# A change to a kernel

A Trainium2 kernel in raw Bass. Each change is traced through the code before it is run; then its result is given, and at the end why.

## The inputs

From the reference program:

~~~python
D_MODEL = 1024
BATCH = 1
SEQ = 512
DEPTH = 1
CHUNK = 64
Q_BLOCK = 128
FOX_HEADS = D_MODEL // 128
FOX_HD = 64
FOX_W = FOX_HEADS * FOX_HD
ML_HEADS = 4
ML_HD = D_MODEL // 8
ML_W = ML_HEADS * ML_HD
CONV_K = 4
N_MEM = 256
X_HEADS = 4
X_HD = D_MODEL // X_HEADS
D_FF = 4 * D_MODEL
N_BRANCH = 2
EPS = 1e-6
SPLIT_SIZES = (FOX_W, FOX_W, FOX_W, FOX_HEADS,
               2 * ML_W, ML_W, ML_W, ML_HEADS, ML_HEADS,
               N_BRANCH * D_MODEL)
IN_WIDTH = sum(SPLIT_SIZES)
SPLIT_POINTS = tuple(int(s) for s in np.cumsum(SPLIT_SIZES)[:-1])
kernel_name = "hybrid_fox_mlstm_gated_trunk"
_drawn_inputs = setup_inputs
def setup_inputs(seed: int = 0) -> dict:
    key = jax.random.key(seed)
    ks = jax.random.split(key, 32)
    f32 = jnp.float32
    def nrm(k, shape, fan_in):
        return jax.random.normal(k, shape, f32) * (fan_in ** -0.5)
    def gain(k, shape):
        return 1.0 + 0.02 * jax.random.normal(k, shape, f32)
    return {
        "x": jax.random.normal(ks[0], (BATCH, SEQ, D_MODEL), f32),
        "mem": jax.random.normal(ks[1], (BATCH, N_MEM, D_MODEL), f32),
        "norm_mix": gain(ks[2], (DEPTH, D_MODEL)),
        "norm_xattn": gain(ks[3], (DEPTH, D_MODEL)),
        "norm_mem": gain(ks[4], (DEPTH, D_MODEL)),
        "norm_mlp": gain(ks[5], (DEPTH, D_MODEL)),
        "w_in": nrm(ks[6], (DEPTH, D_MODEL, IN_WIDTH), D_MODEL),
        "b_fox_f": jax.random.uniform(ks[7], (DEPTH, FOX_HEADS), f32, 2.0, 5.0),
        "b_mlstm_i": 0.1 * jax.random.normal(ks[8], (DEPTH, ML_HEADS), f32),
        "b_mlstm_f": jax.random.uniform(ks[9], (DEPTH, ML_HEADS), f32, 3.0, 6.0),
        "b_gate": 0.01 * jax.random.normal(ks[10], (DEPTH, N_BRANCH * D_MODEL), f32),
        "conv_w": nrm(ks[11], (DEPTH, CONV_K, 2 * ML_W), CONV_K),
        "conv_b": 0.01 * jax.random.normal(ks[12], (DEPTH, 2 * ML_W), f32),
        "mlstm_norm": gain(ks[13], (DEPTH, ML_W)),
        "w_up_fox": nrm(ks[14], (DEPTH, FOX_W, D_MODEL), FOX_W),
        "w_up_mlstm": nrm(ks[15], (DEPTH, ML_W, D_MODEL), ML_W),
        "w_mix_out": nrm(ks[16], (DEPTH, D_MODEL, D_MODEL), D_MODEL),
        "w_xq": nrm(ks[17], (DEPTH, D_MODEL, D_MODEL), D_MODEL),
        "w_xkv": nrm(ks[18], (DEPTH, D_MODEL, 2 * D_MODEL), D_MODEL),
        "w_xo": nrm(ks[19], (DEPTH, D_MODEL, D_MODEL), D_MODEL),
        "w_mlp_in": nrm(ks[20], (DEPTH, D_MODEL, D_FF), D_MODEL),
        "w_mlp_out": nrm(ks[21], (DEPTH, D_FF, D_MODEL), D_FF),
        "norm_final": gain(ks[22], (D_MODEL,)),
    }
def setup_inputs(seed=0):
    import zlib
    import numpy as np
    out = dict(_drawn_inputs(seed))
    spreads = {}
    factors = {'norm_mix': 4.647,
     'norm_xattn': 8.0,
     'norm_mem': 8.0,
     'norm_mlp': 9.179,
     'b_mlstm_i': 64.0,
     'b_gate': 8.0,
     'conv_b': 24.327,
     'mlstm_norm': 8.0,
     'norm_final': 22.46}
    for name, (base, spread) in spreads.items():
        noise = np.random.default_rng([zlib.crc32(name.encode()), seed]).standard_normal(out[name].shape)
        drawn = base * np.exp(spread * noise) if base else spread * noise
        out[name] = __import__('jax').numpy.asarray(drawn.astype(out[name].dtype))
    for name, factor in factors.items():
        out[name] = (out[name] * factor).astype(out[name].dtype)
    return out
~~~

## The kernel

This version passes the check below. Parts that the changes do not touch are left out, as marked.

~~~python
from contextlib import ExitStack
import concourse.bass as bass
from concourse import mybir
F32 = mybir.dt.float32
F32R = mybir.dt.float32r
BF16 = mybir.dt.bfloat16
I32 = mybir.dt.int32
ALU = mybir.AluOpType
ACT = mybir.ActivationFunctionType
AX_X = mybir.AxisListType.X
P = 128
TOK = 512
NT = TOK // P
DM = 1024
KT = DM // P
FF = 4 * DM
MEM = 256
FOX_HEADS, FOX_HD = 8, 64
ML_HEADS, ML_HD = 4, 128
X_HEADS, X_HD = 4, 256
HALF_W = 512
CONV_K = 4
EPS = 1e-6
HIDE = -1e30
C_FQ, C_FK, C_FV, C_FF = 0, 512, 1024, 1536
C_MQ, C_MK, C_MV, C_MO, C_MI, C_GF, C_GM = 1544, 2056, 2568, 3080, 3592, 3600, 4624
RING = 12
LOT = 4
STAGES = 2
HEAD_AHEAD = 3
N_FOX = FOX_HEADS * NT
N_ML = ML_HEADS * NT
N_X = X_HEADS * NT
ML0, X0 = N_FOX, N_FOX + N_ML
KB = 1024
def make_units():
    u = [
        ("fox_v", "w_in", 0, KT, C_FV, NT),
        ("fox_q", "w_in", 0, KT, C_FQ, 4),
        ("fox_k", "w_in", 0, KT, C_FK, 4),
        ("conv_q", "w_in", 0, KT, C_MQ, 4),
        ("conv_k", "w_in", 0, KT, C_MK, 4),
        ("ml_v", "w_in", 0, KT, C_MV, NT),
        ("ml_o", "w_in", 0, KT, C_MO, 4),
        ("gate_fox0", "w_in", 0, KT, C_GF, 4),
        ("gate_ml0", "w_in", 0, KT, C_GM, 4),
        ("gate_fox1", "w_in", 0, KT, C_GF + HALF_W, 4),
        ("up_fox0", "w_up_fox", 0, 4, 0, 4),
        ("up_ml0", "w_up_mlstm", 0, 4, 0, 4),
        ("gate_ml1", "w_in", 0, KT, C_GM + HALF_W, 4),
        ("up_fox1", "w_up_fox", 0, 4, HALF_W, 4),
        ("up_ml1", "w_up_mlstm", 0, 4, HALF_W, 4),
        ("mix0", "w_mix_out", 0, KT, 0, NT),
# ... lines 54 to 71 left out
UNITS = make_units()
UNIT = {u[0]: n for n, u in enumerate(UNITS)}
SLAB0 = [sum(u[3] for u in UNITS[:n]) for n in range(len(UNITS) + 1)]
GROUP0 = [sum(u[5] for u in UNITS[:n]) for n in range(len(UNITS) + 1)]
def make_halves():
    halves = []
    for n, u in enumerate(UNITS):
        cs, groups = range(u[3] // 4), range(u[5])
        if u[0] == "mlp_in0":
            halves += [(n, j, c, 0, TOK - P) for j in (0, 1) for c in cs]
            halves += [(n, j, c, TOK - P, TOK) for j in (0, 1) for c in cs]
            groups = groups[2:]
        width = MEM if u[0].startswith("mem_k") else TOK
        halves += [(n, j, c, 0, width) for j in groups for c in cs]
    return halves
HALVES = make_halves()
HALF_AT = {h[:3]: i for i, h in enumerate(HALVES)}
FIRST_HALF = {h[0]: i for i, h in reversed(list(enumerate(HALVES)))}
def group_end(n, j):
    return HALF_AT[(n, j, UNITS[n][3] // 4 - 1)] + 1
def kind(n):
    return UNITS[n][0].rstrip("0123456789")
def order(n):
    return int(UNITS[n][0][len(kind(n)):] or 0)
def by_tokens(n):
    return kind(n) in ("fox_v", "ml_v", "mix", "mem_v", "x_out", "mlp_out")
def free_after(pair):
    s = 2 * pair + 1 - RING
    if s < 0:
        return -1
    n = max(i for i in range(len(UNITS)) if SLAB0[i] <= s)
    return HALF_AT[(n, UNITS[n][5] - 1, (s - SLAB0[n]) // 4)]
def make_steps():
    steps = []
    at = {}
    def before(h, *what):
        at.setdefault(h, ([], []))[0].extend(what)
    def after(h, *what):
        at.setdefault(h, ([], []))[1].extend(what)
    def first(name):
        return FIRST_HALF[UNIT[name]]
    steps += [("norm", 0), ("split_weights", 0), ("norm_turn", 0), ("norm_split", 0), ("split_weights", 1),
              ("norm", 1), ("split_weights", 2), ("split_weights", 3)]
    after(1, ("norm_turn", 1), ("norm_split", 1), ("norm", 2))
    after(2, ("norm_turn", 2), ("norm_split", 2), ("norm", 3))
    after(4, ("norm_turn", 3), ("norm_split", 3), ("split_weights", 4), ("split_weights", 5))
    before(first("fox_q") + 2, ("parameters", 0))
    before(first("fox_q") + 6, ("gates", 0))
    after(first("fox_q") + 6, ("gate_rows", 0))
    before(first("fox_k"), ("gate_turn", 0))
    before(first("conv_q") - 4, ("decay", 0))
    h0 = first("conv_q")
    place = [h0 + t + (2 if t >= ML0 else 0) for t in range(X0)]
    for t in range(X0):
        before(place[t] + 4, ("values", t))
    for t in range(X0):
        before(place[t] + 2, ("turn", t))
    for t in range(X0):
        if t == 0:
            before(place[t], ("head_split", 0))
        before(place[t], ("scores", t))
        after(place[t], ("probs", t))
    for t in range(X0):
        after(place[t] + 2, ("turned", t))
    for h in range(1, FOX_HEADS):
        after(place[NT * h] - HEAD_AHEAD, ("head_split", h))
    for c in range(KT):
        g = group_end(UNIT["conv_q" if c < 4 else "conv_k"], c % 4) - 1
        after(g + 1, ("conv_tanh", c))
        after(g + 2, ("conv_silu", c))
    for t in range(2 * NT - 1, ML0, 2 * NT):
        after(place[t] + 4, ("fox_split", t // (2 * NT)))
    for h in range(ML_HEADS):
        w = place[ML0 + NT * h + NT - 1] + 4
        after(w, ("ml_quotient", h))
        after(w + 1, ("ml_squares", h))
        after(w + 2, ("ml_norm", h))
        before(w + 4, ("ml_turn", h))
        after(w + 4, ("ml_split", h))
    before(first("up_ml0"), ("load_residual", 0))
    for m in range(4):
        after(first("up_fox1") + m, ("merge_split", m))
    for m in range(4, KT):
        after(first("up_ml1") + m - 4, ("merge_split", m))
    h = first("mix0")
    for i in range(MEM // P):
        after(h + 2 * i + 2, ("norm", NT + i))
        after(h + 2 * i + 4, ("norm_turn", NT + i), ("norm_split", NT + i))
    for unit, n0, last in (("mix1", NT + 2, 5), ("x_out1", 2 * NT + 2, 3)):
        n = UNIT[unit]
        for i in range(NT):
            g = group_end(n, i) - 1
            after(g, ("norm", n0 + i))
            after(g + (2 if i < NT - 1 else last), ("norm_turn", n0 + i), ("norm_split", n0 + i))
    n = UNIT[f"mlp_out{2 * FF // DM - 1}"]
    for i in range(NT):
        after(group_end(n, i) - 1, ("norm", 3 * NT + 2 + i), ("store", i))
    hx = first("x_q1")
    for t in range(N_X):
        w = hx + t if t < N_X // 2 else hx + N_X // 2 + 5 * (t - N_X // 2) // 8
        before(w + 1, ("turn", X0 + t))
        after(w + 1, ("turned", X0 + t))
        before(w, ("scores", X0 + t))
        after(w, ("probs", X0 + t))
    for h, w in enumerate((first("mem_v1"), first("mem_v1") + 1, first("x_out0"), first("x_out0"))):
        before(w, ("x_values", h))
        after(w, ("x_split", h))
    pairs = {}
    for pair in range(RING // 2, SLAB0[-1] // 2):
        f = free_after(pair)
        n = max(i for i in range(len(UNITS)) if SLAB0[i] <= 2 * pair)
        need = FIRST_HALF[n] + (2 * pair - SLAB0[n]) // 4
        pairs.setdefault(max(f, min(f + 1 + pair % 2, need - 2)), []).append(pair)
    for i, (n, j, c, *_) in enumerate(HALVES):
        b, a = at.pop(i, ([], []))
        steps += b + [("half", i)]
        steps += [("split_weights", p) for p in pairs.get(i, []) if p % 4 >= 2]
        soon = [x for x in a if x[0] in ("probs", "turned", "conv_tanh", "conv_silu", "split_weights")]
        steps += soon
        if c == UNITS[n][3] // 4 - 1 and HALF_AT[(n, j, c)] == i:
            steps.append(("take", GROUP0[n] + j))
        steps += [x for x in a if x not in soon]
        steps += [("split_weights", p) for p in pairs.get(i, []) if p % 4 < 2]
    assert not at, at
    return steps
def trunk(nc, x, mem, norm_mix, norm_xattn, norm_mem, norm_mlp, w_in, b_fox_f, b_mlstm_i, b_mlstm_f,
# ... lines 198 to 202 left out
    with ExitStack() as ctx:
        def sem(name):
            return ctx.enter_context(nc.semaphore(name))
        def sb(name, shape, dt=F32):
            return ctx.enter_context(nc.sbuf_tensor(name, shape, dt))
# ... lines 208 to 239 left out
        def at(name, kb, shape, dt=F32):
            return nc.alloc_sbuf_tensor_at(name, shape, dt, offset=a0 + int(kb * KB))
        A1 = 96
        act1_hi, act1_lo = at("act1_hi", A1, [P, KT, TOK], F32R), at("act1_lo", A1 + 16, [P, KT, TOK], F32R)
        fox_q, fox_k, fox_v = (at(n, 8 * i, [P, 4, TOK]) for i, n in enumerate(("fox_q", "fox_k", "fox_v")))
        ml_q, ml_k, ml_v = (at(n, 24 + 8 * i, [P, 4, TOK]) for i, n in enumerate(("ml_q", "ml_k", "ml_v")))
        yf_hi, yf_lo = at("yf_hi", 0, [P, 4, TOK], F32R), at("yf_lo", 8, [P, 4, TOK], F32R)
# ... lines 247 to 257 left out
        gate_f = at("gate_f", 70.5, [P, KT, TOK])
        q_pair, k_pair = at("q_pair", 70.5, [P, 2, TOK], F32R), at("k_pair", 74.5, [P, 2, TOK], F32R)
        k_low = at("k_low", 78.5, [P, 2, TOK], F32R)
        ml_th = at("ml_th", 86.5, [P, 4, TOK])
        w16 = at("w16", 94.5, [P, KT, 16])
        w16_hi, w16_lo = at("w16_hi", 95, [P, KT, 16], F32R), at("w16_lo", 95.5, [P, KT, 16], F32R)
        upto = at("upto", 84, [P, P])
        beyond = at("beyond", 84.5, [P, P])
        minus1 = at("minus1", 85, [P, P])
        ones = at("ones", 85.5, [P, P])
        x_tok = at("x_tok", 24, [P, NT, DM])
        scaled = at("scaled", 72, [P, 2, DM])
        row_a = at("row_a", 80, [P, DM])
        row_b = at("row_b", 92, [P, DM])
        act2_hi, act2_lo = at("act2_hi", 0, [P, KT, TOK], F32R), at("act2_lo", 16, [P, KT, TOK], F32R)
        mem_k = at("mem_k", 32, [P, KT, MEM])
        h_tok = at("h_tok", 40, [P, NT, DM])
        mem_hi, mem_lo = at("mem_hi", 56, [P, KT, MEM], F32R), at("mem_lo", 64, [P, KT, MEM], F32R)
        mem_v = at("mem_v", 84, [P, MEM // P, DM])
        mem_tok = at("mem_tok", 86.5, [P, MEM // P, DM])
        x_prob = at("x_prob", 72, [P, 2, MEM])
        x_q = at("x_q", A1, [P, KT, TOK])
        x_prob_t = at("x_prob_t", A1 + 16, [P, X_HEADS, MEM // P, TOK])
        relu = at("relu", 56, [P, 2, TOK])
        relu2 = at("relu2", 60, [P, 2, TOK])
        result = at("result", 72, [P, 2, DM])
        bank = [ctx.enter_context(nc.psum_tensor(f"bank{i}", [P, 512], F32)) for i in range(8)]
        s_x = sem("s_x")
        s_xt = [sem(f"s_x{i}") for i in range(NT)]
        s_small = sem("s_small")
        s_const = sem("s_const")
        s_mem = sem("s_mem")
        s_residual = sem("s_residual")
        s_row_x, s_row_a, s_row_b = sem("s_row_x"), sem("s_row_a"), sem("s_row_b")
        s_param, s_pturned = sem("s_param"), sem("s_pturned")
        s_lot = [sem(f"s_lot{i}") for i in range(STAGES)]
        s_high = sem("s_high")
        s_low = sem("s_low")
        s_half = sem("s_half")
        s_taken = [sem("s_taken0"), sem("s_taken1")]
        s_squares, s_scaled, s_nturn = sem("s_squares"), sem("s_scaled"), sem("s_nturn")
        s_nhigh, s_nlow = sem("s_nhigh"), sem("s_nlow")
        s_w16h, s_w16 = sem("s_w16h"), sem("s_w16")
        s_grows, s_gturn = sem("s_grows"), sem("s_gturn")
        s_gate = sem("s_gate")
        s_gabs, s_gexp, s_gln, s_forget = sem("s_gabs"), sem("s_gexp"), sem("s_gln"), sem("s_forget")
        s_rows, s_dhigh, s_dlow, s_sums = sem("s_rows"), sem("s_dhigh"), sem("s_dlow"), sem("s_sums")
        s_score, s_peak, s_exp, s_prob = sem("s_score"), sem("s_peak"), sem("s_exp"), sem("s_prob")
        s_headh, s_headl = sem("s_headh"), sem("s_headl")
        s_pturn, s_pt, s_value = sem("s_pturn"), sem("s_pt"), sem("s_value")
        s_yfh, s_yfl = sem("s_yfh"), sem("s_yfl")
        s_emt, s_hm = sem("s_emt"), sem("s_hm")
        s_numer = sem("s_numer")
        s_mturn, s_mgate, s_ymh, s_yml = sem("s_mturn"), sem("s_mgate"), sem("s_ymh"), sem("s_yml")
        s_conv_u = sem("s_conv_u")
        s_acc, s_tanh, s_silu = sem("s_acc"), sem("s_tanh"), sem("s_silu")
        s_merged, s_merh, s_merl = sem("s_merged"), sem("s_merh"), sem("s_merl")
        s_xv, s_oh, s_ol = sem("s_xv"), sem("s_oh"), sem("s_ol")
        s_relu, s_relu2, s_ah, s_al = sem("s_relu"), sem("s_relu2"), sem("s_ah"), sem("s_al")
        s_result = sem("s_result")
        s_out = [sem("s_out0"), sem("s_out1")]
        s_chain = sem("s_chain")
        s_prep = sem("s_prep")
        block = ctx.enter_context(nc.Block())
        def taken(eng, g):
            eng.wait_ge(s_taken[g % 2], g // 2 + 1)
        def group_done(eng, g):
            n = max(i for i in range(len(UNITS)) if GROUP0[i] <= g)
            eng.wait_ge(s_half, group_end(n, g - GROUP0[n]))
        def unit_done(eng, name):
            n = UNIT[name]
            eng.wait_ge(s_half, group_end(n, UNITS[n][5] - 1))
        def task(t):
            h, i = (t // NT, t % NT) if t < ML0 else ((t - ML0) // NT, t % NT)
            return h, i, P * (i + 1)
        def head_rows(h):
            lower, upper = slice(0, FOX_HD), slice(FOX_HD, P)
            return (lower, upper) if h % 2 == 0 else (upper, lower)
        def x_bank(h, d):
            return bank[(6 if h < X_HEADS - 1 else 2) + d]
        def decay_at(i):
            return P * i * (i + 1) // 2
        n_norm = 3 * NT + 2
        def norm_source(n):
            if n < NT:
                return x_tok[:, n, :]
            if n < NT + 2:
                return mem_tok[:, n - NT, :]
            return h_tok[:, (n - NT - 2) % NT, :]
        def norm_gains(n):
            return ((row_a, s_row_x, 1), (row_a, s_row_a, 1), (row_b, s_row_b, 1), (row_a, s_row_a, 2),
                    (row_b, s_row_b, 2))[0 if n < NT else 1 if n < NT + 2 else 2 + (n - NT - 2) // NT]
        def norm_target(n, b):
            ks = slice(4 * b, 4 * b + 4)
            if n < NT:
                return act1_hi[:, ks, P * n:P * n + P], act1_lo[:, ks, P * n:P * n + P]
            if n < NT + 2:
                i = n - NT
                return mem_hi[:, ks, P * i:P * i + P], mem_lo[:, ks, P * i:P * i + P]
            i = (n - NT - 2) % NT
            if n < 2 * NT + 2:
                return act2_hi[:, ks, P * i:P * i + P], act2_lo[:, ks, P * i:P * i + P]
            return act1_hi[:, ks, P * i:P * i + P], act1_lo[:, ks, P * i:P * i + P]
        @block.sync
        def _(sp):
            def load_x(i):
                sp.dma_start(x_tok[:, i, :], x[P * i:P * i + P, :]).then_inc(s_xt[i], 16)
# ... lines 365 to 393 left out
            def fill(ins):
                nonlocal n
                ins.then_inc(s_const, 1)
                n += 1
# ... lines 398 to 424 left out
            def small(dst, src):
                nonlocal n_small
                with nc.allow_non_contiguous_dma(reason="small parameters"):
                    pool.dma_start(dst, src, allow_slow_non_contiguous=True).then_inc(s_small, 16)
                n_small += 1
# ... lines 430 to 442 left out
            def load_row(row, gains, s):
                pool.dma_start(row[:], gains.partition_broadcast(P)).then_inc(s, 16)
# ... lines 445 to 451 left out
        def _(act):
            def copy(dst, src, **k):
                return act.activation(dst, src, ACT.Copy, **k)
            def high_weights(pair):
                lot = pair // 2
                act.wait_ge(s_lot[lot % STAGES], 16 * (lot // STAGES + 1))
                f = free_after(pair)
                if f >= 0:
                    act.wait_ge(s_half, f + 1)
                r = (2 * pair) % RING
                copy(w_hi[:, r:r + 2, :], stage[:, lot % STAGES, 2 * (pair % 2):2 * (pair % 2) + 2, :])\
                    .then_inc(s_high, 1)
            def take(g):
                n = max(i for i in range(len(UNITS)) if GROUP0[i] <= g)
                j, k, b = g - GROUP0[n], kind(n), bank[g % 2]
                free = s_taken[g % 2]
                if k in ("fox_q", "up_fox", "up_ml", "mix", "x_out", "mlp_out"):
                    return
                group_done(act, g)
                if k == "fox_k":
                    copy(fox_k[:, j, :], b[:]).then_inc(free, 1)
                elif k == "fox_v":
                    copy(fox_v[:, j, :], b[:]).then_inc(free, 1)
                elif k == "ml_v":
                    copy(ml_v[:, j, :], b[:]).then_inc(free, 1)
                elif k in ("conv_q", "conv_k"):
                    c = j + (4 if k == "conv_k" else 0)
                    if c == 0:
                        act.wait_ge(s_const, N_CONST)
                    if c >= 2:
                        act.wait_ge(s_acc, c - 1)
                    copy(conv_u[:, c % 2, 3:3 + TOK], b[:]).then_inc(s_conv_u, 1)
                    if c >= 2:
                        act.wait_ge(s_silu, c - 1)
# ... lines 486 to 500 left out
                elif k == "mem_k":
                    copy(mem_k[:, 4 * order(n) + j, :], b[:, 0:MEM]).then_inc(free, 1)
                elif k == "x_q":
                    act.activation(x_q[:, 4 * order(n) + j, :], b[:], ACT.Copy, scale=X_HD ** -0.5).then_inc(free, 1)
                elif k == "mem_v":
                    copy(mem_v[:, j, HALF_W * order(n):HALF_W * (order(n) + 1)], b[:]).then_inc(free, 1)
                elif k == "mlp_in":
                    a = 4 * order(n) + j
# ... lines 509 to 511 left out
                    act.wait_ge(s_relu2, a + 1)
                    copy(act2_hi[:, a % KT, :], relu2[:, a % 2, :]).then_inc(s_ah, 1)
            def norm(n):
                if n < NT:
                    act.wait_ge(s_xt[n], 16)
                elif n < NT + 2:
                    act.wait_ge(s_mem, 16)
                else:
                    i = (n - NT - 2) % NT
                    u = ("mix1", "x_out1", f"mlp_out{2 * FF // DM - 1}")[(n - NT - 2) // NT]
                    taken(act, GROUP0[UNIT[u]] + i)
                if 2 <= n < n_norm + 2:
                    act.wait_ge(s_scaled, n - 1 if n < n_norm else n_norm)
# ... lines 525 to 532 left out
            for step, n in steps:
                if step == "split_weights":
                    high_weights(n)
                elif step == "take":
                    take(n)
                elif step == "norm":
                    norm(n)
                elif step == "norm_split":
                    for b in range(2):
                        act.wait_ge(s_nturn, 2 * n + b + 1)
                        copy(norm_target(n, b)[0],
                             bank[2 + 2 * (n % 2) + b][:].rearrange("p (k t) -> p k t", k=4)).then_inc(s_nhigh, 1)
                elif step == "conv_tanh":
                    act.wait_ge(s_acc, n + 1)
                    act.activation(conv_th[:, n % 2, :], conv_acc[:, n % 2, :], ACT.Tanh).then_inc(s_tanh, 1)
                elif step == "gate_rows":
                    act.wait_ge(s_gate, 1)
                    copy(gate_rows[:], bank[6][0:16, :]).then_inc(s_grows, 1)
                elif step == "gate_turn":
                    act.wait_ge(s_gabs, 1)
                    act.activation(soft16[:, 1], soft16[:, 0], ACT.Exp, scale=-1.0).then_inc(s_gexp, 1)
                    act.wait_ge(s_gexp, 1)
                    act.activation(soft16[:, 2], soft16[:, 1], ACT.Ln, bias=1.0).then_inc(s_gln, 1)
                elif step == "decay":
                    for i in range(NT):
                        act.wait_ge(s_rows, i + 1)
                        copy(decay[0:rows, decay_at(i):decay_at(i + 1)], bank[2 + i][0:rows, 0:P * (i + 1)])\
                            .then_inc(s_dhigh, 1)
                elif step == "head_split":
                    if n == 0:
                        for u in ("fox_q", "fox_k"):
                            taken(act, GROUP0[UNIT[u] + 1] - 1)
                            taken(act, GROUP0[UNIT[u] + 1] - 2)
                    if n >= 2:
                        act.wait_ge(s_score, NT * (n - 1))
                    own, other = head_rows(n)
                    copy(q_pair[own, n % 2, :], fox_q[own, n // 2, :]).then_inc(s_headh, 1)
                    copy(k_pair[own, n % 2, :], fox_k[own, n // 2, :]).then_inc(s_headh, 1)
                    copy(k_pair[other, n % 2, :], fox_k[own, n // 2, :]).then_inc(s_headh, 1)
                elif step == "probs" and n < ML0:
                    _, _, keys = task(n)
                    act.wait_ge(s_peak, n + 1)
                    if n >= 2:
                        act.wait_ge(s_pturn, n - 1)
                    act.activation(prob[:, n % 2, 0:keys], bank[2 + n % 2][:, 0:keys], ACT.Exp,
                                   bias=peak[:, n % 2:n % 2 + 1], accum_out=total[:, n % 2:n % 2 + 1])\
                        .then_inc(s_exp, 1)
                elif step == "probs" and n < X0:
                    _, _, keys = task(n)
                    act.wait_ge(s_peak, n + 1)
                    act.wait_ge(s_prob, n)
                    act.activation(dwt[:, 0:keys], bank[2 + n % 2][:, 0:keys], ACT.Exp,
                                   bias=ml_m[:, n % 2, 1:2]).then_inc(s_exp, 1)
                elif step == "probs":
                    act.wait_ge(s_peak, n + 1)
                    if n - X0 >= 2:
                        act.wait_ge(s_pturn, n - 1)
                    act.activation(x_prob[:, n % 2, :], bank[2 + n % 2][:, 0:MEM], ACT.Exp,
                                   bias=peak[:, n % 2:n % 2 + 1], accum_out=total[:, n % 2:n % 2 + 1])\
                        .then_inc(s_exp, 1)
                elif step == "turned" and n < X0:
                    _, _, keys = task(n)
# ... lines 595 to 597 left out
                    src = bank[4 + n % 2] if n < ML0 else bank[4]
                    copy(prob_t[:, n % 2, 0:keys], src[:, 0:keys]).then_inc(s_pt, 1)
                elif step == "turned":
                    h, i = (n - X0) // NT, n % NT
                    act.wait_ge(s_pturn, n + 1)
                    copy(x_prob_t[:, h, :, P * i:P * i + P],
                         bank[4 + n % 2][:, 0:MEM].rearrange("p (k t) -> p k t", k=2)).then_inc(s_pt, 1)
                elif step == "fox_split":
                    act.wait_ge(s_value, 2 * NT * (n + 1))
                    copy(yf_hi[:, n, :], bank[6 + n % 2][:]).then_inc(s_yfh, 1)
                elif step == "ml_quotient":
                    act.wait_ge(s_prob, ML0 + NT * (n + 1))
# ... lines 610 to 620 left out
                elif step == "x_split":
                    for d in range(2):
                        act.wait_ge(s_xv, 2 * n + d + 1)
                        copy(act2_hi[:, 2 * n + d, :], x_bank(n, d)[:]).then_inc(s_oh, 1)
        @block.vector
        def _(dve):
            links = [0]
            def link(ins):
                links[0] += 1
                ins.then_inc(s_chain, 1)
                dve.wait_ge(s_chain, links[0])
            def inverse_root(dst, val, half, tmp):
                link(dve.tensor_scalar(tmp.bitcast(I32), val.bitcast(I32), 1, None, ALU.arith_shift_right))
                link(dve.tensor_scalar(dst.bitcast(I32), tmp.bitcast(I32), -1.0, float(0x5F3759DF), ALU.mult, ALU.add))
                for _ in range(3):
                    if dst.shape[1] == 1:
                        link(dve.scalar_tensor_tensor(tmp, dst, half, dst, ALU.mult, ALU.mult))
                    else:
                        link(dve.tensor_tensor(tmp, dst, dst, ALU.mult))
                        link(dve.tensor_tensor(tmp, tmp, half, ALU.mult))
                    link(dve.scalar_tensor_tensor(dst, tmp, 1.5, dst, ALU.add, ALU.mult))
            def mean_square(val, half, squares, width):
                link(dve.tensor_scalar(val, squares, 1.0 / width, EPS, ALU.mult, ALU.add))
                link(dve.tensor_scalar(half, squares, -0.5 / width, -0.5 * EPS, ALU.mult, ALU.add))
            def low_weights(pair):
                dve.wait_ge(s_high, pair + 1)
                lot, r = pair // 2, (2 * pair) % RING
                src = stage[:, lot % STAGES, 2 * (pair % 2):2 * (pair % 2) + 2, :]
                dve.tensor_tensor(w_lo[:, r:r + 2, :], src, w_hi[:, r:r + 2, :].bitcast(F32), ALU.subtract)\
                   .then_inc(s_low, 1)
            def take(g):
                n = max(i for i in range(len(UNITS)) if GROUP0[i] <= g)
                j, k, b = g - GROUP0[n], kind(n), bank[g % 2]
                free = s_taken[g % 2]
                if k == "fox_q":
                    group_done(dve, g)
                    dve.tensor_scalar(fox_q[:, j, :], b[:], FOX_HD ** -0.5, None, ALU.mult).then_inc(free, 1)
                elif k in ("conv_q", "conv_k"):
                    c = j + (4 if k == "conv_k" else 0)
                    u, acc = conv_u[:, c % 2, :], conv_acc[:, c % 2, :]
                    taken(dve, g)
                    for q in range(CONV_K - 1):
                        ins = dve.scalar_tensor_tensor(acc, u[:, q:q + TOK], conv_taps[:, c, q:q + 1], acc,
# ... lines 664 to 667 left out
                elif k == "up_fox":
                    group_done(dve, g)
                    t = 4 * order(n) + j
                    taken(dve, GROUP0[UNIT[f"gate_fox{order(n)}"]] + j)
                    dve.scalar_tensor_tensor(gate_f[:, t, :], gate_f[:, t, :], 1.0, b[:], ALU.add, ALU.mult)\
                       .then_inc(free, 1)
                elif k == "up_ml":
                    group_done(dve, g)
                    t = 4 * order(n) + j
                    taken(dve, GROUP0[UNIT[f"gate_ml{order(n)}"]] + j)
                    dve.scalar_tensor_tensor(gate_m[:, j, :], gate_m[:, j, :], 1.0, b[:], ALU.add, ALU.mult)\
                       .then_inc(free, 1)
                    taken(dve, g)
                    taken(dve, GROUP0[UNIT[f"up_fox{order(n)}"]] + j)
                    dve.tensor_tensor(gate_f[:, t, :], gate_f[:, t, :], gate_m[:, j, :], ALU.add)\
                       .then_inc(s_merged, 1)
                elif k in ("mix", "x_out", "mlp_out"):
# ... lines 685 to 688 left out
                    elif k == "x_out":
                        taken(dve, GROUP0[UNIT[f"mix{c}"]] + j)
                    elif order(n) < 2:
                        taken(dve, GROUP0[UNIT[f"x_out{c}"]] + j)
                    else:
                        taken(dve, GROUP0[UNIT[f"mlp_out{order(n) - 2}"]] + j)
                    dst = h_tok[:, j, HALF_W * c:HALF_W * (c + 1)]
                    dve.tensor_tensor(dst, b[:], dst, ALU.add).then_inc(free, 1)
                elif k == "mlp_in":
                    a = 4 * order(n) + j
                    taken(dve, g)
                    if a >= 2:
                        dve.wait_ge(s_al, a - 1)
# ... lines 702 to 704 left out
                    dve.tensor_tensor(act2_lo[:, a % KT, :], relu2[:, a % 2, :],
                                      act2_hi[:, a % KT, :].bitcast(F32), ALU.subtract).then_inc(s_al, 1)
            def silu(c):
                dst = ml_q[:, c, :] if c < 4 else ml_k[:, c - 4, :]
                dve.wait_ge(s_tanh, c + 1)
                dve.scalar_tensor_tensor(dst, conv_th[:, c % 2, :], 1.0, conv_acc[:, c % 2, :], ALU.add, ALU.mult)\
                   .then_inc(s_silu, 1)
            def norm(n):
                st = stat[:, n % 2, :]
                dve.wait_ge(s_squares, n + 1)
                mean_square(st[:, 1:2], st[:, 3:4], st[:, 0:1], DM)
                inverse_root(st[:, 2:3], st[:, 1:2], st[:, 3:4], st[:, 4:5])
                row, s_row, loads = norm_gains(n)
                dve.wait_ge(s_row, 16 * loads)
                dst, done = (scaled, s_scaled) if n < n_norm else (result, s_result)
                dve.scalar_tensor_tensor(dst[:, n % 2, :], norm_source(n), st[:, 2:3], row[:],
                                         ALU.mult, ALU.mult).then_inc(done, 1)
            h3, g3 = (v[:].rearrange("p (i e) -> p i e", i=NT) for v in (ml_h, ml_h2))
            for step, n in steps:
                if step == "split_weights":
                    low_weights(n)
                elif step == "take":
                    take(n)
                elif step == "norm":
                    norm(n)
                elif step == "norm_split":
                    for b in range(2):
                        hi, lo = norm_target(n, b)
                        dve.wait_ge(s_nhigh, 2 * n + b + 1)
                        src = bank[2 + 2 * (n % 2) + b][:].rearrange("p (k t) -> p k t", k=4)
                        dve.tensor_tensor(lo, src, hi.bitcast(F32), ALU.subtract).then_inc(s_nlow, 1)
                elif step == "parameters":
                    dve.wait_ge(s_pturned, 1)
                    dve.tensor_scalar(param[:], bank[6][:, 0:n_param], 0.5, None, ALU.mult).then_inc(s_prep, 1)
                    dve.wait_ge(s_small, 16 * N_SMALL)
                    link(dve.tensor_copy(w16_hi[:], w16[:]))
                    dve.tensor_tensor(w16_lo[:], w16[:], w16_hi[:].bitcast(F32), ALU.subtract).then_inc(s_w16, 1)
                elif step == "conv_silu":
                    silu(n)
                elif step == "gate_turn":
                    dve.wait_ge(s_gturn, 1)
                    b16 = bias16[:].unsqueeze(1).to_broadcast([P, NT, 16])
                    link(dve.tensor_tensor(gate16[:], bank[7][:, 0:16 * NT].rearrange("p (i g) -> p i g", g=16),
                                           b16, ALU.add))
                    f = gate16[:, :, 0:rows]
                    dve.scalar_tensor_tensor(soft16[:, 0], f, -1.0, f, ALU.mult, ALU.max).then_inc(s_gabs, 1)
                    dve.wait_ge(s_gln, 1)
                    link(dve.tensor_scalar(soft16[:, 1], f, -1.0, 0.0, ALU.mult, ALU.max))
                    link(dve.tensor_tensor(forget[:], soft16[:, 1], soft16[:, 2], ALU.add))
                    dve.wait_ge(s_const, N_CONST)
                    dve.tensor_copy(enter[:, :, FOX_HEADS:rows], gate16[:, :, rows:16]).then_inc(s_forget, 1)
                elif step == "decay":
                    for i in range(NT):
                        dve.wait_ge(s_dhigh, i + 1)
                        dve.tensor_tensor(decay[32:32 + rows, decay_at(i):decay_at(i + 1)],
                                          bank[2 + i][0:rows, 0:P * (i + 1)],
                                          decay[0:rows, decay_at(i):decay_at(i + 1)].bitcast(F32),
                                          ALU.subtract).then_inc(s_dlow, 1)
                    dve.wait_ge(s_sums, 1)
                    link(dve.tensor_scalar(c_tile[:], bank[6][:, 0:NT * rows].rearrange("p (i g) -> p i g", i=NT),
                                           -1.0, None, ALU.mult))
                    link(dve.tensor_scalar(c_all[:], bank[6][:, 64:64 + NT * rows].rearrange("p (i g) -> p i g", i=NT),
                                           -1.0, None, ALU.mult))
                elif step == "head_split":
                    own, other = head_rows(n)
                    dve.wait_ge(s_headh, 3 * n + 1)
                    dve.tensor_tensor(q_pair[other, n % 2, :], fox_q[own, n // 2, :],
                                      q_pair[own, n % 2, :].bitcast(F32), ALU.subtract).then_inc(s_headl, 1)
                    dve.wait_ge(s_headh, 3 * n + 2)
                    dve.tensor_tensor(k_low[own, n % 2, :], fox_k[own, n // 2, :],
                                      k_pair[own, n % 2, :].bitcast(F32), ALU.subtract).then_inc(s_headl, 1)
                elif step == "probs" and (n < ML0 or n >= X0):
                    keys = task(n)[2] if n < ML0 else MEM
                    i2 = n % 2
                    dve.wait_ge(s_score, n + 1)
                    dve.tensor_reduce(peak[:, i2:i2 + 1], bank[2 + i2][:, 0:keys], AX_X, ALU.max, negate=True)\
                       .then_inc(s_peak, 1)
                    dve.wait_ge(s_exp, n + 1)
                    link(dve.reciprocal(inv[:, i2:i2 + 1], total[:, i2:i2 + 1]))
                    p = prob[:, i2, 0:keys] if n < ML0 else x_prob[:, i2, :]
                    dve.tensor_scalar(p, p, inv[:, i2:i2 + 1], None, ALU.mult).then_inc(s_prob, 1)
                elif step == "probs":
                    h, i, keys = task(n)
                    i2, row = n % 2, FOX_HEADS + task(n)[0]
                    dve.wait_ge(s_score, n + 1)
                    link(dve.tensor_reduce(ml_m[:, i2, 0:1], bank[2 + i2][:, 0:keys], AX_X, ALU.max))
                    link(dve.scalar_tensor_tensor(ml_top[:, h, i:i + 1], ml_m[:, i2, 0:1], c_tile[:, i, row:row + 1],
                                                  c_all[:, i, row:row + 1], ALU.add, ALU.max))
                    dve.tensor_tensor(ml_m[:, i2, 1:2], c_tile[:, i, row:row + 1], ml_top[:, h, i:i + 1],
                                      ALU.subtract).then_inc(s_peak, 1)
                    dve.wait_ge(s_exp, n + 1)
                    dve.wait_ge(s_pturn, n - 1)
                    dve.tensor_tensor_reduce(prob[:, i2, 0:keys], bank[5][:, 0:keys], dwt[:, 0:keys],
                                             ML_HD ** -0.5, 0.0, ALU.mult, ALU.add,
                                             ml_den[:, h, i:i + 1]).then_inc(s_prob, 1)
                elif step == "fox_split":
                    dve.wait_ge(s_yfh, n + 1)
                    dve.tensor_tensor(yf_lo[:, n, :], bank[6 + n % 2][:], yf_hi[:, n, :].bitcast(F32), ALU.subtract)\
                       .then_inc(s_yfl, 1)
                elif step == "ml_quotient":
# ... lines 805 to 827 left out
                elif step == "ml_split":
# ... lines 829 to 832 left out
                    dve.scalar_tensor_tensor(ym_lo[:, n, :], ml_h2[:], ml_gain[:, n:n + 1],
                                             ym_hi[:, n, :].bitcast(F32), ALU.mult, ALU.subtract).then_inc(s_yml, 1)
                elif step == "merge_split":
                    dve.wait_ge(s_merh, n + 1)
                    dve.scalar_tensor_tensor(act1_lo[:, n, :], gate_f[:, n, :], 0.5, act1_hi[:, n, :].bitcast(F32),
                                             ALU.mult, ALU.subtract).then_inc(s_merl, 1)
                elif step == "x_split":
                    for d in range(2):
                        dve.wait_ge(s_oh, 2 * n + d + 1)
                        dve.tensor_tensor(act2_lo[:, 2 * n + d, :], x_bank(n, d)[:],
                                          act2_hi[:, 2 * n + d, :].bitcast(F32), ALU.subtract).then_inc(s_ol, 1)
        @block.tensor
        def _(pe):
# ... lines 846 to 867 left out
            def half(i):
                n, j, c, col, end = HALVES[i]
                nk, g, name = UNITS[n][3], GROUP0[n] + j, kind(n)
                hi, lo = sources.get(name, (act1_hi, act1_lo))
                if c == 0 and g >= 2:
                    taken(pe, g - 2)
                dst = bank[g % 2][:, col:end]
                for k in range(4 * c, 4 * c + 4):
# ... lines 876 to 894 left out
            def norm_turn(n):
                pe.wait_ge(s_scaled, n + 1)
                if n == 0:
                    pe.wait_ge(s_const, N_CONST)
                if n >= 2:
                    pe.wait_ge(s_nlow, 2 * (n - 1))
                for b in range(2):
                    for q in range(4):
                        k = 4 * b + q
                        ins = pe.transpose(bank[2 + 2 * (n % 2) + b][:, P * q:P * q + P],
                                           scaled[:, n % 2, P * k:P * k + P], ident[:])
                    ins.then_inc(s_nturn, 1)
            def gates():
                pe.wait_ge(s_w16, 1)
                pe.wait_ge(s_nlow, 2 * NT)
                pe.wait_ge(s_prep, 1)
                for k in range(KT):
                    for q, (a, w) in enumerate(((act1_hi, w16_hi), (act1_hi, w16_lo), (act1_lo, w16_hi))):
                        ins = pe.matmul(bank[6][0:16, :], w[:, k, :], a[:, k, :],
                                        start=(k == 0 and q == 0), stop=(k == KT - 1 and q == 2))
                ins.then_inc(s_gate, 1)
# ... lines 916 to 921 left out
                        for u in range(j, max(i, j + 1)):
                            m = upto if j == i else beyond if u == j else minus1
                            ins = pe.matmul(dst, forget[:, u, :], m[:], start=False, stop=(u == max(i, j + 1) - 1))
                    ins.then_inc(s_rows, 1)
                for i in range(NT):
                    pe.matmul(bank[6][:, rows * i:rows * i + rows], upto[:], forget[:, i, :], start=True, stop=True)
                for i in range(NT):
                    for u in range(i + 1):
                        ins = pe.matmul(bank[6][:, 64 + rows * i:64 + rows * i + rows],
                                        (upto if u == i else ones)[:], forget[:, u, :],
                                        start=(u == 0), stop=(u == i))
                ins.then_inc(s_sums, 1)
            def scores(t):
                h, i, keys = task(t)
                if t == 0:
                    pe.wait_ge(s_dlow, NT)
                if t >= 2:
                    pe.wait_ge(s_exp, t - 1)
                s = bank[2 + t % 2]
                cols = slice(decay_at(i), decay_at(i) + keys)
                if t < ML0:
                    own, _ = head_rows(h)
                    if i == 0:
                        pe.wait_ge(s_headh, 3 * (h + 1))
                        pe.wait_ge(s_headl, 2 * (h + 1))
                    pe.matmul(s[:, 0:keys], q_pair[:, h % 2, P * i:P * i + P], k_pair[:, h % 2, 0:keys],
                              start=True, stop=False)
                    pe.matmul(s[:, 0:keys], q_pair[own, h % 2, P * i:P * i + P], k_low[own, h % 2, 0:keys],
                              start=False, stop=False)
                    pe.matmul(s[:, 0:keys], pick[:, h, :], decay[:, cols], start=False, stop=False)
                else:
                    if t == ML0:
                        pe.wait_ge(s_silu, KT)
                        pe.wait_ge(s_pt, ML0)
                    pe.wait_ge(s_prob, t)
                    pe.matmul(bank[5][:, 0:keys], ml_q[:, h, P * i:P * i + P], ml_k[:, h, 0:keys],
                              start=True, stop=True)
                    pe.matmul(s[:, 0:keys], pick[:, FOX_HEADS + h, :], decay[:, cols], start=True, stop=False)
                pe.matmul(s[:, P * i:keys], ident_b[:], hide_b[:], start=False, stop=True).then_inc(s_score, 1)
            def x_scores(t):
                h, i = (t - X0) // NT, t % NT
                if h % 2 == 0 and i == 0:
                    n = UNIT[f"x_q{h // 2}"]
                    taken(pe, GROUP0[n] + 3)
                    taken(pe, GROUP0[n] + 2)
                    pe.wait_ge(s_nlow, 2 * (2 * NT + 2))
                pe.wait_ge(s_exp, t - 1)
                for d in range(2):
                    ins = pe.matmul(bank[2 + t % 2][:, 0:MEM], x_q[:, 2 * h + d, P * i:P * i + P],
                                    mem_k[:, 2 * h + d, :], start=(d == 0), stop=(d == 1))
                ins.then_inc(s_score, 1)
            def turn(t):
                pe.wait_ge(s_prob, t + 1)
                if t < X0:
                    keys, src = task(t)[2], prob[:, t % 2, :]
                    dst = bank[4 + t % 2] if t < ML0 else bank[4]
                    pe.wait_ge(s_pt, t if t >= ML0 else t - 1) if t >= 2 else None
                else:
                    keys, src, dst = MEM, x_prob[:, t % 2, :], bank[4 + t % 2]
                    pe.wait_ge(s_pt, t - 1)
                for j in range(keys // P):
                    ins = pe.transpose(dst[:, P * j:P * j + P], src[:, P * j:P * j + P], ident[:])
                ins.then_inc(s_pturn, 1)
            def values(t):
                h, i, _ = task(t)
                pe.wait_ge(s_pt, t + 1)
                if t < ML0:
                    pair, r = h // 2, FOX_HD * (h % 2)
                    if t == 0:
                        taken(pe, GROUP0[UNIT["fox_v"] + 1] - 1)
                        taken(pe, GROUP0[UNIT["fox_v"] + 1] - 2)
                    if pair >= 2:
                        pe.wait_ge(s_yfl, pair - 1)
# ... lines 995 to 998 left out
                else:
                    if h < 2:
                        pe.wait_ge(s_yfl, 3 + h)
                    else:
                        pe.wait_ge(s_mgate, h - 1)
                    taken(pe, GROUP0[UNIT["ml_v"] + 1] - 1)
                    taken(pe, GROUP0[UNIT["ml_v"] + 1] - 2)
                    for j in range(i + 1):
                        ins = pe.matmul(bank[6 + h % 2][:, P * i:P * i + P], prob_t[:, t % 2, P * j:P * j + P],
                                        ml_v[:, j, ML_HD * h:ML_HD * (h + 1)], start=(j == 0), stop=(j == i))
                ins.then_inc(s_value, 1)
            def ml_turn(h):
                pe.wait_ge(s_hm, h + 1)
                for i in range(NT):
                    ins = pe.transpose(bank[6 + h % 2][:, P * i:P * i + P], ml_h[:, P * i:P * i + P], ident[:])
                ins.then_inc(s_mturn, 1)
            def x_values(h):
                pe.wait_ge(s_pt, X0 + NT * (h + 1))
                n = UNIT[f"mem_v{h // 2}"]
                taken(pe, GROUP0[n] + 1)
                taken(pe, GROUP0[n])
                if 0 < h < X_HEADS - 1:
                    pe.wait_ge(s_ol, 2 * h)
# ... lines 1022 to 1058 left out
N_SMALL = 6
N_CONST = 18
_INS = ["x", "mem", "norm_mix", "norm_xattn", "norm_mem", "norm_mlp", "w_in", "b_fox_f", "b_mlstm_i",
        "b_mlstm_f", "b_gate", "conv_w", "conv_b", "mlstm_norm", "w_up_fox", "w_up_mlstm", "w_mix_out",
        "w_xq", "w_xkv", "w_xo", "w_mlp_in", "w_mlp_out", "norm_final"]
def kernel(**inputs):
# ... lines 1065 to 1069 left out
    for name in _INS:
# ... lines 1071 to 1074 left out
        args.append(nc.dram_tensor(f"in_{name}", a.shape, F32, kind="ExternalInput").ap())
    args.append(nc.dram_tensor("out_0", (TOK, DM), F32, kind="ExternalOutput").ap())
# ... lines 1077 to 1080 left out
~~~

## The check

Each version is built for the chip and then run in the instruction-level simulator with its race detector on. The run must end, and the outputs must be finite and agree with the reference within bounds. A version can fail by a data race, a semaphore race, a deadlock, NaN or inf, wrong values, a read of memory that it has not written, or a refusal by the build. The simulator fills memory that was never written with NaN and refuses most reads of bytes that still belong to an earlier tile.

## Change 1, to the kernel above

~~~diff
--- before.py
+++ after.py
@@ -27,7 +27,7 @@
 RING = 12
 LOT = 4
 STAGES = 2
-HEAD_AHEAD = 3
+Q_AHEAD, K_AHEAD = 4, 4
 N_FOX = FOX_HEADS * NT
 N_ML = ML_HEADS * NT
 N_X = X_HEADS * NT
@@ -128,13 +128,15 @@
         before(place[t] + 2, ("turn", t))
     for t in range(X0):
         if t == 0:
-            before(place[t], ("head_split", 0))
+            before(place[t] - 3, ("q_split", 0))
+            before(place[t], ("k_split", 0))
         before(place[t], ("scores", t))
         after(place[t], ("probs", t))
     for t in range(X0):
         after(place[t] + 2, ("turned", t))
     for h in range(1, FOX_HEADS):
-        after(place[NT * h] - HEAD_AHEAD, ("head_split", h))
+        after(place[NT * h] - Q_AHEAD, ("q_split", h))
+        after(place[NT * h] - K_AHEAD, ("k_split", h))
     for c in range(KT):
         g = group_end(UNIT["conv_q" if c < 4 else "conv_k"], c % 4) - 1
         after(g + 1, ("conv_tanh", c))
@@ -148,7 +150,6 @@
         after(w + 2, ("ml_norm", h))
         before(w + 4, ("ml_turn", h))
         after(w + 4, ("ml_split", h))
-    before(first("up_ml0"), ("load_residual", 0))
     for m in range(4):
         after(first("up_fox1") + m, ("merge_split", m))
     for m in range(4, KT):
@@ -165,7 +166,7 @@
             after(g + (2 if i < NT - 1 else last), ("norm_turn", n0 + i), ("norm_split", n0 + i))
     n = UNIT[f"mlp_out{2 * FF // DM - 1}"]
     for i in range(NT):
-        after(group_end(n, i) - 1, ("norm", 3 * NT + 2 + i), ("store", i))
+        after(group_end(n, i) - 1, ("norm", 3 * NT + 2 + i))
     hx = first("x_q1")
     for t in range(N_X):
         w = hx + t if t < N_X // 2 else hx + N_X // 2 + 5 * (t - N_X // 2) // 8
@@ -282,7 +283,6 @@
         relu2 = at("relu2", 60, [P, 2, TOK])
         result = at("result", 72, [P, 2, DM])
         bank = [ctx.enter_context(nc.psum_tensor(f"bank{i}", [P, 512], F32)) for i in range(8)]
-        s_x = sem("s_x")
         s_xt = [sem(f"s_x{i}") for i in range(NT)]
         s_small = sem("s_small")
         s_const = sem("s_const")
@@ -297,13 +297,13 @@
         s_taken = [sem("s_taken0"), sem("s_taken1")]
         s_squares, s_scaled, s_nturn = sem("s_squares"), sem("s_scaled"), sem("s_nturn")
         s_nhigh, s_nlow = sem("s_nhigh"), sem("s_nlow")
-        s_w16h, s_w16 = sem("s_w16h"), sem("s_w16")
+        s_w16 = sem("s_w16")
         s_grows, s_gturn = sem("s_grows"), sem("s_gturn")
         s_gate = sem("s_gate")
         s_gabs, s_gexp, s_gln, s_forget = sem("s_gabs"), sem("s_gexp"), sem("s_gln"), sem("s_forget")
         s_rows, s_dhigh, s_dlow, s_sums = sem("s_rows"), sem("s_dhigh"), sem("s_dlow"), sem("s_sums")
+        s_qh, s_ql, s_kh, s_kl = sem("s_qh"), sem("s_ql"), sem("s_kh"), sem("s_kl")
         s_score, s_peak, s_exp, s_prob = sem("s_score"), sem("s_peak"), sem("s_exp"), sem("s_prob")
-        s_headh, s_headl = sem("s_headh"), sem("s_headl")
         s_pturn, s_pt, s_value = sem("s_pturn"), sem("s_pt"), sem("s_value")
         s_yfh, s_yfl = sem("s_yfh"), sem("s_yfl")
         s_emt, s_hm = sem("s_emt"), sem("s_hm")
@@ -558,17 +558,19 @@
                         act.wait_ge(s_rows, i + 1)
                         copy(decay[0:rows, decay_at(i):decay_at(i + 1)], bank[2 + i][0:rows, 0:P * (i + 1)])\
                             .then_inc(s_dhigh, 1)
-                elif step == "head_split":
+                elif step in ("q_split", "k_split"):
+                    u = UNIT["fox_q" if step == "q_split" else "fox_k"]
                     if n == 0:
-                        for u in ("fox_q", "fox_k"):
-                            taken(act, GROUP0[UNIT[u] + 1] - 1)
-                            taken(act, GROUP0[UNIT[u] + 1] - 2)
+                        taken(act, GROUP0[u + 1] - 1)
+                        taken(act, GROUP0[u + 1] - 2)
                     if n >= 2:
                         act.wait_ge(s_score, NT * (n - 1))
                     own, other = head_rows(n)
-                    copy(q_pair[own, n % 2, :], fox_q[own, n // 2, :]).then_inc(s_headh, 1)
-                    copy(k_pair[own, n % 2, :], fox_k[own, n // 2, :]).then_inc(s_headh, 1)
-                    copy(k_pair[other, n % 2, :], fox_k[own, n // 2, :]).then_inc(s_headh, 1)
+                    if step == "q_split":
+                        copy(q_pair[own, n % 2, :], fox_q[own, n // 2, :]).then_inc(s_qh, 1)
+                    else:
+                        copy(k_pair[own, n % 2, :], fox_k[own, n // 2, :]).then_inc(s_kh, 1)
+                        copy(k_pair[other, n % 2, :], fox_k[own, n // 2, :]).then_inc(s_kh, 1)
                 elif step == "probs" and n < ML0:
                     _, _, keys = task(n)
                     act.wait_ge(s_peak, n + 1)
@@ -765,14 +767,16 @@
                                            -1.0, None, ALU.mult))
                     link(dve.tensor_scalar(c_all[:], bank[6][:, 64:64 + NT * rows].rearrange("p (i g) -> p i g", i=NT),
                                            -1.0, None, ALU.mult))
-                elif step == "head_split":
+                elif step == "q_split":
                     own, other = head_rows(n)
-                    dve.wait_ge(s_headh, 3 * n + 1)
+                    dve.wait_ge(s_qh, n + 1)
                     dve.tensor_tensor(q_pair[other, n % 2, :], fox_q[own, n // 2, :],
-                                      q_pair[own, n % 2, :].bitcast(F32), ALU.subtract).then_inc(s_headl, 1)
-                    dve.wait_ge(s_headh, 3 * n + 2)
+                                      q_pair[own, n % 2, :].bitcast(F32), ALU.subtract).then_inc(s_ql, 1)
+                elif step == "k_split":
+                    own, other = head_rows(n)
+                    dve.wait_ge(s_kh, 2 * n + 1)
                     dve.tensor_tensor(k_low[own, n % 2, :], fox_k[own, n // 2, :],
-                                      k_pair[own, n % 2, :].bitcast(F32), ALU.subtract).then_inc(s_headl, 1)
+                                      k_pair[own, n % 2, :].bitcast(F32), ALU.subtract).then_inc(s_kl, 1)
                 elif step == "probs" and (n < ML0 or n >= X0):
                     keys = task(n)[2] if n < ML0 else MEM
                     i2 = n % 2
@@ -942,8 +946,9 @@
                 if t < ML0:
                     own, _ = head_rows(h)
                     if i == 0:
-                        pe.wait_ge(s_headh, 3 * (h + 1))
-                        pe.wait_ge(s_headl, 2 * (h + 1))
+                        pe.wait_ge(s_ql, h + 1)
+                        pe.wait_ge(s_kh, 2 * (h + 1))
+                        pe.wait_ge(s_kl, h + 1)
                     pe.matmul(s[:, 0:keys], q_pair[:, h % 2, P * i:P * i + P], k_pair[:, h % 2, 0:keys],
                               start=True, stop=False)
                     pe.matmul(s[:, 0:keys], q_pair[own, h % 2, P * i:P * i + P], k_low[own, h % 2, 0:keys],
~~~

### Trace

1. The hunks, in order.
 - `HEAD_AHEAD = 3` becomes `Q_AHEAD, K_AHEAD = 4, 4`.
 - `make_steps`: head 0 gets `q_split` before half `place[0] - 3` and `k_split` before `place[0]`. Heads 1 to 7 get both after `place[NT * h] - 4`.
 - `("load_residual", 0)` and `("store", i)` leave the step list.
 - Semaphores `s_x`, `s_w16h`, `s_headh`, `s_headl` go; `s_qh`, `s_ql`, `s_kh`, `s_kl` come.
 - ACT: the split is in two steps, touching `q_pair`, `k_pair`, `fox_q`, `fox_k`, `s_taken`, `s_score`.
 - DVE: it is in two steps, touching `q_pair[other]` and `k_low[own]`.
 - PE: `scores` waits on `s_ql`, `s_kh`, `s_kl`.

2. Positions. Groups are fox_v 0-3, fox_q 4-7, fox_k 8-11, conv_q from 12. With h0 = `first("conv_q")`, fox_k fills halves h0-8 to h0-1, two per group. Thus `place[0] - 3` is half h0-3, the second half of group 10, and follows the `decay` step at h0-4. `place[t] = h0 + t` for t < 32, so head h splits after half h0+4(h-1). For h=1 that is h0, for h=4 h0+12, for h=7 h0+24. All are real halves, so `assert not at, at` holds.

3. Order inside a half. `probs` and `turned` are in `soon`, emitted first; the splits come among the remaining `after` entries, q before k. Head 4's splits therefore follow `probs` 12 and precede `scores` 13. `scores` 16, the first that needs them, comes before half h0+16.

4. Does head 0's early `q_split` read finished `fox_q`? `u = UNIT["fox_q"...]`, so `GROUP0[u + 1] - 1` is 7 and the other is 6. `taken` waits for `s_taken[1] >= 4` and `s_taken[0] >= 4`. Could group 8 supply the fourth increment of `s_taken[0]`? Its matmuls are behind `taken(pe, g - 2)`, that is group 6, so no. Those counts also include groups 4 and 5. DVE produces them in steps before h0-3.

5. Head 0's `k_split` waits for groups 11 and 10, counts 6 and 6. ACT made both copies in earlier `take` steps, the last one after half h0-1. The wait is satisfiable and covers the ACT readback of `fox_k`.

6. What lay in `q_pair` at that earlier moment? `q_pair` is 70.5 to 74.5 KB; slot 0 is 70.5 to 72.5 and meets `scaled` (72 to 80) in its last half KB. The last early reader of `scaled` is `norm_turn` 3 on PE. ACT waited in `norm_split` 3 for `s_nturn >= 8`, well before h0-3, and a DVE write comes behind `s_qh`. The old bytes are finished with. `upto`, `beyond`, `minus1`, `ones` start at 84, above all three split buffers (`k_low` ends at 82.5). `k_low` meets `row_a` at 80, whose readers for norms 0-3 are DVE instructions. The `scaled` results, passed through PE and ACT, are ordered before `s_qh` and `s_kh`. Buffers defined in lines 247 to 257 cannot be checked.

7. The early ACT `q_split` 0 no longer has a group 11 completion before it, which had placed it after PE's `s_sums` matmuls. Does it need that? It touches only `fox_q` and `q_pair`, no PSUM. ACT's `decay` step has already waited for `s_rows` 4. The sums read `upto`, `ones`, `forget`; the first two are elsewhere, and the address of `forget` is not printed. Nothing printed conflicts.

8. Slot reuse for heads 2 and up. Both ACT steps wait `s_score >= NT * (n - 1)`. For n=2 that is 4, tasks 0-3 of head 0, the last user of slot 0. For n=4 it is 12, through task 11 of head 2. For n=7 it is 24, through task 23 of head 5. `s_score` is incremented by the last matmul of a task, and the Trainium skill's TensorE page says matmuls start and complete in program order. Does one more half of lead make that wait reach a later step? Head 2 splits after half h0+4; `scores` 4 preceded it, so count 4 is already behind.

9. DVE halves of the split. `s_qh >= n + 1`: ACT increments once per head, so the (n+1)th is head n's own copy. `s_kh >= 2 * n + 1`: two per head, and the first of head n is the `own` copy, the only one that DVE reads. For n=0 it is 1, n=3 it is 7, n=7 it is 15. DVE writes `q_pair[other]` and `k_low[own]` only after these, hence after ACT's `s_score` wait. The WAR with PE is carried through. The two inputs of each subtraction share start rows, so neither has SBUF inputs in different quadrants.

10. PE `scores`, i == 0: `s_ql >= h + 1`, `s_kh >= 2 * (h + 1)`, `s_kl >= h + 1`. There is no direct wait on `s_qh`. Is `q_pair[own]` covered? DVE's increment of `s_ql` follows its wait on `s_qh >= h + 1`, so it is. `k_pair[other]` is the second `s_kh` increment, covered by 2(h+1): 2 at h=0, 16 at h=7. Totals are 8, 8, 16, 8, so no wait asks for more than its total. Each semaphore has one incrementing engine.

11. A cycle? ACT at `q_split` n needs scores from earlier steps. DVE needs ACT's same step. PE needs both only at `scores` 4n, later in the list. At half h0+4(h-1), c is 0, so no `take` lies between. The next take's waits on `s_acc` and `s_silu` refer to conv steps whose relative order is unchanged. No wait points forward.

12. Later aliasing: `gate_f` at 70.5 covers these buffers, and its writes come after all splits. The last split moves earlier, which cannot enlarge that conflict; the gate take's own lines are left out.

13. Removed steps. The printed ACT and DVE loops have no branch for `load_residual` or `store`. The SP body (lines 365 to 393) and the end of PE are left out, so whether SP consumed them is not visible. `s_residual`, `s_result`, `s_out` remain, and no printed line uses the removed `s_x` or `s_w16h`. No printed line shows a consumer that loses its step.

14. Weighing. No fault follows from the printed lines. The riskiest new access is ACT's write of `q_pair` slot 0 at half h0-3, over the tail of `scaled`, closed by ACT's earlier `act.wait_ge(s_nturn, 2 * n + b + 1)` at n=3. For reuse, `act.wait_ge(s_score, NT * (n - 1))` closes both new steps. The residual risk is in unseen consumers of the dropped steps and unseen buffer addresses. The expectation is a pass.

Verdict before the run: it passes the check (chance of passing: 90 in 100).

### Result

The version passed the check.

## Why change 1 passed

A near version deadlocked:

~~~text
DeadlockException: Deadlock detected!
simulate(): machine quiescent with 17 timeline(s) still parked — deadlock:
  core 0 I-130: parked on SemWait { wait: SyncWait { sync_type: semaphore, id: 116, ant_name: Some("s_low"), wait_mode: sem_ge_imm, wait_value: Some(16), wait_reg: None }, receive_overhead_ns: 0 }
  core 0 I-1918: parked on SemWait { wait: SyncWait { sync_type: semaphore, id: 139, ant_name: Some("s_kh"), wait_mode: sem_ge_imm, wait_value: Some(1), wait_reg: None }, receive_overhead_ns: 7 }
[cut]
~~~

From that version to this one:

~~~diff
--- before.py
+++ after.py
@@ -129,5 +129,6 @@
     for t in range(X0):
         if t == 0:
-            before(place[t] - 1, ("q_split", 0), ("k_split", 0))
+            before(place[t] - 3, ("q_split", 0))
+            before(place[t], ("k_split", 0))
         before(place[t], ("scores", t))
         after(place[t], ("probs", t))
~~~

ACT runs its steps in list order, and ACT itself makes the `fox_k` copies: `copy(fox_k[:, j, :], b[:]).then_inc(free, 1)`. The last, for group 11, comes in the `take` after half h0-1, where h0 is `first("conv_q")`. `k_split` 0 waits for that copy with `taken(act, GROUP0[u + 1] - 1)`, which is `s_taken[1] >= 6`. `before(place[t], ("k_split", 0))` puts the wait after that `take`, so the sixth increment is already behind it.

The near version had both splits in `before(place[t] - 1, ...)`, ahead of half h0-1. ACT would then wait for an increment that only its own later `take` can give. The printed message shows `s_kh` parked at 1. That matches DVE's `dve.wait_ge(s_kh, 2 * n + 1)` at n=0; PE's first `s_kh` wait is for 2. No ACT copy had raised `s_kh`. The `s_low` wait is likely a downstream victim; its issuing line is not printed, and ACT's own wait lies in the cut part.

`q_split` 0 can go at h0-3 because it needs only groups 6 and 7, whose takes are long past. The deciding rule comes from the code: no engine may wait for an increment that stands later in its own stream.

On a chip. No chip run of this version is shown, and a pass in the simulator leaves that open.

The trace in hindsight. The forecast was right. Step 5 decided it: it places ACT's last `fox_k` copy after half h0-1, ahead of `k_split` 0, with counts 6 and 6. Step 4 does the same for groups 6 and 7.

Step 14 is false in "over the tail of `scaled`": `q_pair` slot 0 ends at 72.5 and `scaled` begins at 72, so the overlap is the first half KB. The `s_nturn` wait for 8 still covers it. Step 14 also ranked this access as riskiest, whereas the near run points to the place of `k_split` 0.

Steps 6, 7, 12 and 13 left doubts over unprinted addresses and consumers. The pass settles, for the simulator only, that the dropped steps and the unseen addresses do no harm.

To carry over. When a step that waits for a unit's last group is moved earlier in a shared step list, find which engine makes that group's increment. If it is the waiting engine, the step must stay behind that engine's own `take`.
